# A change to a kernel

A Trainium2 kernel in raw Bass for eight cores. Each change is traced through the code before it is run; then its result is given, and at the end why.

## The inputs

From the reference program:

~~~python
D_MODEL = 1024
BATCH = 16
SEQ = 2048
DEPTH = 1
EPS = 1e-6
POOL_WINDOWS = (2, 4, 8, 16)
N_POOL_GROUPS = len(POOL_WINDOWS)
POOL_WIDTH = D_MODEL // 2
POOL_GC = POOL_WIDTH // N_POOL_GROUPS
HEAD_DIM = 64
N_Q_HEADS = (D_MODEL // 2) // HEAD_DIM
N_KV_HEADS = 2
GROUP = N_Q_HEADS // N_KV_HEADS
ATTN_WIDTH = N_Q_HEADS * HEAD_DIM
KV_WIDTH = N_KV_HEADS * HEAD_DIM
WINDOW = 128
BLOCK = 128
NEG_INF = -1e30
ROPE_THETA = 500000.0
ROT_DIM = HEAD_DIM // 4
N_BRANCHES = 2
GATE_WIDTH = N_BRANCHES * D_MODEL
IN_SPLITS = (POOL_WIDTH, POOL_WIDTH + ATTN_WIDTH, POOL_WIDTH + ATTN_WIDTH + KV_WIDTH,
             POOL_WIDTH + ATTN_WIDTH + 2 * KV_WIDTH)
IN_WIDTH = POOL_WIDTH + ATTN_WIDTH + 2 * KV_WIDTH + GATE_WIDTH
D_FF = 4 * D_MODEL
def setup_inputs(seed: int = 0) -> dict:
    key = jax.random.key(seed)
    ks = jax.random.split(key, 16)
    nrm = jax.random.normal
    f32 = jnp.float32
    def gain(k):
        return 1.0 + 0.1 * nrm(k, (DEPTH, D_MODEL), f32)
    return {
        "x": nrm(ks[0], (BATCH, SEQ, D_MODEL), f32),
        "g_mix_pre": gain(ks[1]),
        "w_in": nrm(ks[2], (DEPTH, D_MODEL, IN_WIDTH), f32) * D_MODEL ** -0.5,
        "b_in": 0.02 * nrm(ks[3], (DEPTH, IN_WIDTH), f32),
        "w_pool": nrm(ks[4], (DEPTH, N_POOL_GROUPS, POOL_GC, POOL_GC), f32) * POOL_GC ** -0.5,
        "pool_scale": 1.0 + 0.1 * nrm(ks[5], (DEPTH, POOL_WIDTH), f32),
        "attn_sinks": 0.5 * nrm(ks[6], (DEPTH, N_Q_HEADS), f32),
        "w_branch_pool": nrm(ks[7], (DEPTH, POOL_WIDTH, D_MODEL), f32) * POOL_WIDTH ** -0.5,
        "w_branch_attn": nrm(ks[8], (DEPTH, ATTN_WIDTH, D_MODEL), f32) * ATTN_WIDTH ** -0.5,
        "w_out": nrm(ks[9], (DEPTH, D_MODEL, D_MODEL), f32) * D_MODEL ** -0.5,
        "g_mix_post": gain(ks[10]),
        "g_mlp_pre": gain(ks[11]),
        "w_up": nrm(ks[12], (DEPTH, D_MODEL, D_FF), f32) * D_MODEL ** -0.5,
        "w_down": nrm(ks[13], (DEPTH, D_FF, D_MODEL), f32) * D_FF ** -0.5,
        "g_mlp_post": gain(ks[14]),
    }
~~~

## The kernel

This version passes the check below. Parts that the changes do not touch are left out, as marked.

~~~python
import contextlib
import numpy as np
import concourse.bass as bass
import concourse.mybir as mybir
from concourse.bass_utils import run_bass_kernel_spmd
F32 = mybir.dt.float32
BF16 = mybir.dt.bfloat16
I32 = mybir.dt.int32
AF = mybir.ActivationFunctionType
ALU = mybir.AluOpType
AX = mybir.AxisListType
NCORES = 8
# ... lines 13 to 16 left out
T = 512
NT = TOK_PER_CORE // T
LAST = NT - 1
EPS = 1e-6
ROPE_THETA = 500000.0
MAGIC = 12582912.0
# ... lines 23 to 30 stand in the diff
        self.known = known
        self.seen = {}
        self.value = {}
        self.sem = {}
    def inc(self, sem, *key, by=1):
        self.value[sem] = self.value.get(sem, 0) + by
        self.seen[(sem,) + key] = (sem, self.value[sem])
        return self.sem[sem], by
    def same(self, sem, *key, as_):
        self.seen[(sem,) + key] = self.seen[as_]
    def ge(self, sem, *key):
        name, value = self.known[(sem,) + key] if self.known is not None else ("c_dve", 1)
        return self.sem[name], value
def build_once(known):
    nc = bass.Bass("TRN2", target_bir_lowering=False, dynamic_dma_scratch_size=4096)
    es = contextlib.ExitStack()
    ev = Events(known)
    inc, same, ge = ev.inc, ev.same, ev.ge
# ... lines 49 to 52 left out
    w_u = din("w_u", [128, 8, 512])
    w_mix = din("w_mix", [8, 128, 3072])
    w_pool = din("w_pool", [128, 4, 128])
    w_out = din("w_out", [128, 8, 1024])
    w_up = din("w_up", [32, 128, 1024])
    w_down = din("w_down", [32, 128, 1024])
# ... lines 59 to 69 left out
    s_wup = scratch("s_wup", [32, 128, 1024], BF16)
    s_wdn = scratch("s_wdn", [32, 128, 1024], BF16)
# ... lines 72 to 83 left out
    def sb(name, shape, dt):
        t = at(name, shape, dt, place[0])
        place[0] = (end[0] + 31) // 32 * 32
        return t
    zone_up = place[0]
    wqkv = sb("wqkv", [128, 8, 768], BF16)
    wu = sb("wu", [128, 8, 512], BF16)
    xin = sb("xin", [128, 2, 1024], F32)
    htok = sb("htok", [128, 2, 1024], BF16)
    up = sb("up", [128, 4, 528], F32)
    ptmp = sb("ptmp", [128, 2, 528], F32)
# ... lines 95 to 101 stand in the diff
    vb = sb("vb", [128, 8, 128], BF16)
    place[0] = zone_up + 65536
    zone_mix = place[0]
    wmix = sb("wmix", [128, 8, 3072], BF16)
    zone_dn = zone_mix + 32768
    hT = sb("hT", [128, 3, 8, 512], BF16)
    wout = sb("wout", [128, 8, 1024], BF16)
# ... lines 109 to 131 left out
    maskp_i = sb("maskp_i", [128, 128], I32)
    maskc = sb("maskc", [128, 128], BF16)
    maskp = sb("maskp", [128, 128], BF16)
    wpool = sb("wpool", [128, 4, 128], BF16)
# ... lines 136 to 144 stand in the diff
    tmpc = sb("tmpc", [128, 16], F32)
    wup = at("wup", [128, 32, 8, 128], BF16, zone_up)
# ... lines 147 to 162 left out
    pa = es.enter_context(nc.psum_tensor("pa", [128, 1024], F32))
    pb = es.enter_context(nc.psum_tensor("pb", [128, 1024], F32))
    ps = es.enter_context(nc.psum_tensor("ps", [128, 2, 2, 256], F32))
    pt = es.enter_context(nc.psum_tensor("pt", [128, 512], F32))
    pv = es.enter_context(nc.psum_tensor("pv", [128, 512], F32))
    ps_bank = [ps[:, n, :, :].rearrange("p a b -> p (a b)") for n in range(2)]
    bank = [pa[:, 0:512], pa[:, 512:1024], pb[:, 0:512], pb[:, 512:1024], ps_bank[0], ps_bank[1], pt[:], pv[:]]
    def bank16(h):
        return bank[h].bitcast(BF16).rearrange("p (j n) -> p j n", j=8)
    pt16 = bank16(6)
    ps_alt = pa[:, :].rearrange("p (k g n) -> p k g n", k=2, g=2)
    tmpn = gt[:].rearrange("p a b n -> p a (b n)")
    diffs = (diff_even, diff_odd)
    wpoolf = gt[:, 0, 0, :].rearrange("p (g c) -> p g c", g=4)
# ... lines 177 to 183 stand in the diff
        ev.sem[name] = es.enter_context(nc.semaphore("d_" + name))
    PRE, POST, MLP, FF = range(4)
# ... lines 186 to 198 stand in the diff
        r0 = n * T + b * 128
        return slice(r0, r0 + 128)
    def x_buffer(n, b):
        return xres[:, b % 2, :] if n < 2 and b >= 2 else xin[:, b % 2, :]
    def x_loaded(n, b):
# ... lines 204 to 212 stand in the diff
        return 0 if t < LAST - 1 or (b + LAST - t) % 2 == 0 else 2
    def sync_program(sp):
        def const(out, in_, sem, key=""):
            with nc.allow_non_contiguous_dma(reason="small constant load"):
                sp.dma_start(out=out, in_=in_).then_inc(*inc(sem, key, by=16))
        def load_x(n, b):
            if n == 1 or n == 2 and b < 2:
                sp.wait_ge(*ge("h", n - 1, b))
            elif n >= 2:
                sp.wait_ge(*ge("h", *divmod(n * 4 + b - 2, 4)))
            sp.dma_start(out=x_buffer(n, b), in_=x_d[rows(n, b), :]).then_inc(*inc(x_loaded(n, b), n, b, by=16))
# ... lines 224 to 230 stand in the diff
            if n >= 3 and b == 0:
                sp.wait_ge(*ge("ga_mm", n - 3, 7))
            s = n % 3
            sp.dma_start_transpose(out=hT[:, s, :, b * 128:(b + 1) * 128], in_=h_d[rows(n, b), :]).then_inc(
                *inc("ht%d" % (s * 4 + b), n, b, by=16))
        def load_res(t, b):
            if t > 0 or b >= 2:
                before = divmod(t * 4 + b - 2, 4)
                sp.wait_ge(*ge("xs%d" % (b % 2), *before))
                sp.wait_ge(*ge("h2", *before))
            else:
                sp.wait_ge(*ge("h", 1, 2 + b))
            sp.dma_start(out=xres[:, b % 2, :], in_=x_d[rows(t, b), :]).then_inc(*inc("rl%d" % (b % 2), t, b, by=16))
        def store_x1(t, b):
            sp.wait_ge(*ge("x1", t, b))
            sp.dma_start(out=x1_d[rows(t, b), :], in_=xres[:, b % 2, :]).then_inc(*inc("xs%d" % (b % 2), t, b, by=16))
        def store_h2(t, b):
# ... lines 248 to 258 stand in the diff
            for b in range(4):
                sp.wait_ge(*ge("hs%d" % (b % 2), t, b))
                sp.dma_start_transpose(out=h2T[:, t % 2, :, b * 128:(b + 1) * 128], in_=h2_d[rows(t, b), :]).then_inc(
                    *inc("h2t%d" % ((t % 2) * 4 + b), t, by=16))
        load_x(0, 0)
        const(gpre[:], g_mix_pre.partition_broadcast(128), "c_gpre")
        for b in range(1, 4):
            load_x(0, b)
        const(bqkv[:], b_qkv.partition_broadcast(128), "c_qkv")
        const(bug[:], b_ug, "c_small", "bug")
        const(pscale[:], pool_scale, "c_small", "pscale")
        const(wpoolf, w_pool, "c_small", "wpool")
# ... lines 271 to 283 stand in the diff
            if t == LAST - 1:
# ... lines 285 to 287 left out
            if t == LAST:
                sp.wait_ge(*ge("pv_mm", LAST, 7))
                sp.wait_ge(*ge("diff", LAST, 3))
# ... lines 291 to 295 left out
            if t >= 1:
# ... lines 297 to 302 stand in the diff
            if t >= 1:
                store_h2(t - 1, 3)
                load_res(t, 1)
            if t == LAST:
                sp.wait_ge(*ge("ba_mm", LAST, 7))
# ... lines 308 to 318 stand in the diff
                if 0 <= t < LAST and b >= 2:
                    store_h2(t, b - 2)
                if t >= 0 and b >= 2:
                    load_res(t, b)
# ... lines 323 to 327 left out
        sp.wait_ge(*ge("mixn", LAST, 3))
        sp.dma_start(out=gpost2[:], in_=g_mlp_post.partition_broadcast(128)).then_inc(*inc("gpost2", by=16))
# ... lines 330 to 344 left out
        for t in range(NT):
# ... lines 346 to 349 left out
            for b in range(4):
                n = t * 4 + b
                sp.wait_ge(*ge("y", t, b))
                sp.dma_start(out=y_d[rows(t, b), :], in_=xb[:, n % 3, :]).then_inc(*inc("ys%d" % (n % 3), n, by=16))
# ... lines 354 to 357 left out
    def tensor_program(pe):
# ... lines 359 to 362 left out
            freed_by[h] = released
# ... lines 364 to 370 stand in the diff
                lhsT = hT[:, n % 3, k, b * 128:(b + 1) * 128]
                pe.matmul(pb[:, 0:512], lhsT=lhsT, rhs=wqkv[:, k, 0:512], start=k == 0, stop=k == 7)
# ... lines 373 to 379 stand in the diff
                m = pe.transpose(bank16(h)[:, k, :], htok[:, b % 2, k * 128:(k + 1) * 128], ident[:])
            m.then_inc(*inc("h_tr", n, b))
        def qk_transposes(n, b):
            take(6, "qkev", n, b, 1)
            pe.wait_ge(*ge("rope", n, b, 3))
            pe.wait_ge(*ge("qkvp", n, b, 2))
            for g in range(5):
                m = pe.transpose(pt16[:, g, :], qkb[:, b % 2, g * 128:(g + 1) * 128], ident[:])
            m.then_inc(*inc("qk_tr", n, b))
        def pool_in(n, c):
# ... lines 390 to 396 stand in the diff
                m = pe.matmul(bank[in_bank(n, c)], lhsT=wu[:, k, c * 128:(c + 1) * 128], rhs=hT[:, n % 3, k, :], start=k == 0, stop=k == 7)
            m.then_inc(*inc("u_mm", n, c))
        def fuse(fo):
            take(0, "fused", fo)
            if fo == 0:
                pe.wait_ge(*ge("c_dve", "wpool"))
            for g in range(4):
                m = pe.matmul(bank[0][:, g * 128:(g + 1) * 128], lhsT=wpool[:, g, :],
                              rhs=wmix[:, fo, 2048 + g * 128:2048 + (g + 1) * 128], start=True, stop=True)
            m.then_inc(*inc("fuse_mm", fo))
        def scores(a, hs):
            tb, h = divmod(hs, 2)
            gb = block(a, hs)
# ... lines 410 to 426 stand in the diff
        def prob_transposes(a, hs):
            take(6, "ptm", a, hs, 1)
            pe.wait_ge(*ge("pn", a, hs))
            for j in range(4):
                m = pe.transpose(pt16[:, j, :], pn[:, j, :], ident[:])
            m.then_inc(*inc("pt_mm", a, hs))
        def values(a, hs):
            h = hs % 2
            gb = block(a, hs)
            take(7, "yat", a, hs)
            pe.wait_ge(*ge("ptm", a, hs, 1))
            parts = ([(ptp, (gb - 1) % 8)] if gb > 0 else []) + [(ptc, gb % 8)]
            for n, (probs, ks) in enumerate(parts):
                for kv in range(2):
                    r0 = kv * 64
# ... lines 442 to 446 left out
        def gate(t, fo, i):
# ... lines 448 to 451 left out
            for k in range(8):
                c0 = (k * 2 + i) * 128
                m = pe.matmul(bank[2 + i], lhsT=wmix[:, fo, c0:c0 + 128], rhs=hT[:, t % 3, k, :], start=k == 0, stop=k == 7)
            m.then_inc(*inc(name + "_mm", t, fo))
        def branch(t, fo, i):
# ... lines 457 to 464 left out
            for c in range(4):
                c0 = 2048 + (i * 4 + c) * 128
# ... lines 467 to 483 left out
        pe.wait_ge(*ge("c_dve", "ident"))
# ... lines 485 to 490 left out
        for t in range(-1, NT):
            a, n = t + 1, t + 2
            for fo in range(8):
# ... lines 494 to 499 left out
                elif fo == 0:
# ... lines 501 to 506 stand in the diff
                if a < NT and fo > 0:
                    prob_transposes(a, fo - 1)
                if t >= 0:
                    gate(t, fo, 1)
                    branch(t, fo, 0)
# ... lines 512 to 519 stand in the diff
                if a < NT and b == 0:
                    prob_transposes(a, 7)
                if n < NT:
                    if t >= 0 and b > 0:
                        qk_transposes(n, b - 1)
# ... lines 525 to 530 left out
        for t in range(NT):
# ... lines 532 to 542 left out
            for b in range(4):
# ... lines 544 to 547 left out
                for j in range(32):
                    if b == 0:
                        pe.wait_ge(*ge("act", t, j))
                    if t == 0 and b == 0 and j % 4 == 0:
                        pe.wait_ge(*ge("wl%d" % (8 + j // 4)))
# ... lines 553 to 556 left out
    def scalar_program(sc):
        def pre_square(n, b):
# ... lines 559 to 570 stand in the diff
                sc.wait_ge(*ge("diff", n - 1, c))
                sc.wait_ge(*ge("halo", n - 1))
            sc.activation(out=up[:, c, 16:528], in_=bank[in_bank(n, c)], func=AF.Identity, bias=bug[:, c:c + 1]).then_inc(*inc("u", n, c))
        def qk_evict(n, b):
            gb = (n % 4) * 4 + b
            sc.wait_ge(*ge("qk_tr", n, b))
# ... lines 577 to 583 stand in the diff
            if fo >= 2:
                sc.wait_ge(*ge("merged", t, fo - 2))
            elif t > 0:
# ... lines 587 to 601 stand in the diff
            if a >= 2 and hs == 0:
                sc.wait_ge(*ge("ba_mm", a - 2, 7))
            sc.copy(out=yattn[:, a % 2, 2 * h:2 * h + 2, tb * 128:(tb + 1) * 128],
                    in_=pv[:, h * 256:(h + 1) * 256].rearrange("p (g q) -> p g q", g=2)).then_inc(*inc("yat", a, hs))
        def fuse(fo):
            sc.wait_ge(*ge("fuse_mm", fo))
            sc.copy(out=wmix[:, fo, 2048:2560], in_=bank[0]).then_inc(*inc("fused", fo))
        def post_square(t, b):
            sc.wait_ge(*ge("wo_mm", t, b))
            if b >= 2:
                sc.wait_ge(*ge("x1", t, b - 2))
            two = pa if wo_pair(t, b) == 0 else pb
            sc.activation(out=tmpn[:, b % 2, :], in_=two[:, :], func=AF.Square, scale=1.0 / 32.0,
                          accum_out=stat(POST, t, b, 0)).then_inc(*inc("postsq", t, b))
        def x1_square(t, b):
            sc.wait_ge(*ge("x1", t, b))
            if t > 0 or b >= 2:
                sc.wait_ge(*ge("hs%d" % (b % 2), *divmod(t * 4 + b - 2, 4)))
            sc.activation(out=h2b[:, b % 2, :], in_=xres[:, b % 2, :], func=AF.Square, scale=1.0 / 32.0,
                          accum_out=stat(MLP, t, b, 0)).then_inc(*inc("x1sq", t, b))
        for name, tab in (("sint", sint), ("cost", cost)):
            sc.wait_ge(*ge("c_dve", name))
            sc.activation(out=tab[:], in_=angt, func=AF.Sin).then_inc(*inc("c_act", name))
        for b in range(4):
            pre_square(0, b)
            if b > 0:
                copy_hT(0, b - 1)
        copy_hT(0, 3)
# ... lines 630 to 637 stand in the diff
                if fo == 0 and t > 0:
# ... lines 639 to 650 stand in the diff
                    fuse(fo)
# ... lines 652 to 654 left out
                    gate(t, fo, 1)
# ... lines 656 to 664 stand in the diff
                if 0 <= t < LAST and b > 0:
                    post_square(t, b - 1)
# ... lines 667 to 673 stand in the diff
                    values(a, 7)
                if 0 <= t < LAST and b > 0:
                    x1_square(t, b - 1)
        for t in range(NT):
            for j in range(32):
# ... lines 679 to 687 left out
                sc.activation(out=rl[:, (t * 32 + j) % 3, :], in_=bank[4 + j % 4], func=AF.Relu).then_inc(*inc("relu", t, j))
            for b in range(4):
# ... lines 690 to 695 left out
                sc.activation(out=tmp2[:, b % 2, :], in_=two[:, :], func=AF.Square, scale=1.0 / 32.0,
                              accum_out=stat(FF, t, b, 0)).then_inc(*inc("ffsq", t, b))
    def vector_program(ve):
        step = [0]
        def after(m):
            step[0] += 1
            m.then_inc(*inc("c_dve", step[0]))
            ve.wait_ge(*ge("c_dve", step[0]))
            return ("c_dve", step[0])
        def norm(n, b):
            ve.wait_ge(*ge("rs", PRE, n, b))
            if n == 0 and b == 0:
                ve.wait_ge(*ge("c_gpre", ""))
            ve.scalar_tensor_tensor(out=htok[:, b % 2, :], in0=x_buffer(n, b), scalar=stat(PRE, n, b, 2), in1=gpre[:],
                                    op0=ALU.mult, op1=ALU.mult).then_inc(*inc("h", n, b))
        def qkv(n, b):
            gb = (n % 4) * 4 + b
# ... lines 713 to 717 left out
            ve.tensor_tensor(out=vb[:, gb % 8, :], in0=pb[:, 640:768], in1=bqkv[:, 640:768], op=ALU.add).then_inc(*inc("qkvp", n, b, 0))
            if n > 0 or b >= 2:
                before = divmod(n * 4 + b - 2, 4)
                ve.wait_ge(*ge("rope", *before, 3))
                ve.wait_ge(*ge("qk_tr", *before))
            heads = pb[:, 0:640].rearrange("p (h d) -> p h d", h=10)
            bias = bqkv[:, 0:640].rearrange("p (h d) -> p h d", h=10)
            ve.tensor_tensor(out=qkrot[:, b % 2, :, :], in0=heads[:, :, 0:16], in1=bias[:, :, 0:16],
                             op=ALU.add).then_inc(*inc("qkvp", n, b, 1))
# ... lines 727 to 747 stand in the diff
                ve.wait_ge(*ge("pv_mm", *divmod(a * 8 + hs - 1, 8)))
            ve.tensor_tensor(out=ptp[:], in0=pt16[:, 0:4, :], in1=maskp[:].unsqueeze(1).broadcast_to([128, 4, 128]),
                             op=ALU.mult).then_inc(*inc("ptm", a, hs, 0))
            ve.tensor_tensor(out=ptc[:], in0=pt16[:, 0:4, :], in1=maskc[:].unsqueeze(1).broadcast_to([128, 4, 128]),
# ... lines 752 to 761 stand in the diff
                ve.wait_ge(*ge(mm, t, fo))
                g = gt[:, fo % 2, i, :]
                ve.scalar_tensor_tensor(out=g, in0=g, scalar=1.0, in1=bank[i], op0=ALU.add, op1=ALU.mult).then_inc(*inc("t12", t, fo, i))
        def post_gain(t, b):
            two = pa if wo_pair(t, b) == 0 else pb
            ve.wait_ge(*ge("postsq", t, b))
            if t == 0 and b == 0:
                ve.wait_ge(*ge("c_gains", ""))
            ve.tensor_tensor(out=tmpn[:, b % 2, :], in0=two[:, :], in1=gpost[:], op=ALU.mult).then_inc(*inc("mixn", t, b))
        def residual(t, b):
            ve.wait_ge(*ge("rs", POST, t, b))
            ve.wait_ge(*ge("mixn", t, b))
            ve.wait_ge(*ge("rl%d" % (b % 2), t, b))
            ve.scalar_tensor_tensor(out=xres[:, b % 2, :], in0=tmpn[:, b % 2, :], scalar=stat(POST, t, b, 2), in1=xres[:, b % 2, :],
                                    op0=ALU.mult, op1=ALU.add).then_inc(*inc("x1", t, b))
# ... lines 777 to 780 left out
        def pool_diff(a, gi):
            w = 2 ** (gi + 1)
            cur = ptmp[:, WIN_LAST[gi], :]
            ve.wait_ge(*ge("win", a, gi, gi))
            diffT = diffs[a % 2]
            if a > 1:
                ve.wait_ge(*ge("bp_mm", a - 2, 7))
            m = ve.scalar_tensor_tensor(out=diffT[:, gi, :], in0=cur[:, 16:528], scalar=1.0 / w, in1=up[:, gi, 16:528],
                                        op0=ALU.mult, op1=ALU.subtract)
            if a % 4 != 0:
                m.then_inc(*inc("diff", a, gi))
                return
            m.then_inc(*inc("win_d", a, gi, 0))
            ve.tensor_tensor(out=tmpc[:, 0:15], in0=cur[:, 16:31], in1=invc[:, gi, 0:15], op=ALU.mult).then_inc(*inc("win_d", a, gi, 1))
            ve.wait_ge(*ge("win_d", a, gi, 1))
            ve.tensor_tensor(out=diffT[:, gi, 0:15], in0=tmpc[:, 0:15], in1=up[:, gi, 16:31], op=ALU.subtract).then_inc(*inc("diff", a, gi))
            ve.wait_ge(*ge("diff", a, gi))
        after(ve.memset(negs[:], NEG))
        ve.wait_ge(*ge("c_pool", "ident"))
        same("c_dve", "ident", as_=after(ve.tensor_copy(out=ident[:], in_=identf)))
        ve.wait_ge(*ge("c_pool", "pos"))
        after(ve.tensor_copy(out=posf, in_=posi))
# ... lines 803 to 805 left out
        c1 = 6.28125
# ... lines 807 to 815 left out
            same("c_dve", name, as_=after(ve.tensor_scalar(out=angt, in0=angt, scalar1=3.1415925, scalar2=-3.1415925,
                                                           op0=ALU.min, op1=ALU.max)))
        for b in range(4):
            norm(0, b)
        ve.wait_ge(*ge("c_pool", "mask"))
        after(ve.tensor_copy(out=maskp_i[:], in_=maskf[:, 0, :]))
        after(ve.tensor_copy(out=maskp[:], in_=maskf[:, 1, :]))
        after(ve.tensor_scalar(out=maskc[:], in0=maskp[:], scalar1=-1.0, scalar2=1.0, op0=ALU.mult, op1=ALU.add))
        after(ve.tensor_scalar(out=nsin[:], in0=sint[:], scalar1=-1.0, scalar2=None, op0=ALU.mult))
        ve.wait_ge(*ge("c_pool", "inv"))
        for gi in range(4):
            after(ve.tensor_copy(out=invc[:, gi, :], in_=invi))
        for gi in range(4):
            after(ve.tensor_scalar(out=invc[:, gi, :], in0=invc[:, gi, :], scalar1=float(2 ** (gi + 1)), scalar2=None, op0=ALU.min))
        after(ve.reciprocal(out=invc[:], in_=invc[:]))
# ... lines 831 to 842 stand in the diff
                if t >= 0 and fo > 0:
                    merge(t, fo - 1)
                if a < NT:
# ... lines 846 to 873 stand in the diff
                if n < NT and t >= 0:
# ... lines 875 to 881 left out
        for t in range(NT):
            for j in range(32):
# ... lines 884 to 888 left out
                ve.wait_ge(*ge("relu", t, j))
# ... lines 890 to 892 left out
                ve.tensor_tensor(out=act[:, j, :], in0=r, in1=r, op=ALU.mult).then_inc(*inc("act", t, j))
            for b in range(4):
# ... lines 895 to 898 left out
                ve.scalar_tensor_tensor(out=tmp2[:, b % 2, :], in0=two[:, :], scalar=stat(FF, t, b, 2), in1=gpost2[:],
                                        op0=ALU.mult, op1=ALU.mult).then_inc(*inc("ffn", t, b))
# ... lines 901 to 908 stand in the diff
            po.tensor_scalar(out=stat(kind, t, b, 1), in0=stat(kind, t, b, 0), scalar1=eps, scalar2=None,
                             op0=ALU.add).then_inc(*inc("rs", kind, t, b, "sum"))
            po.wait_ge(*ge("rs", kind, t, b, "sum"))
            po.tensor_tensor(out=stat(kind, t, b, 2), in0=stat(kind, t, b, 1), in1=mhalf[:], op=ALU.pow).then_inc(*inc("rs", kind, t, b))
        def rope(n, b):
            gb = (n % 4) * 4 + b
            q = b % 2
            rot, ra, rb = qkrot[:, q, :, :], ropea[:, q, :, :], ropeb[:, q, :, :]
            po.wait_ge(*ge("qkvp", n, b, 1))
            po.tensor_tensor(out=ra.rearrange("p h (two d) -> p (h two) d", two=2), in0=rot.rearrange("p h (two d) -> p (h two) d", two=2),
                             in1=cost[:, gb, :].unsqueeze(1).broadcast_to([128, 20, 8]), op=ALU.mult).then_inc(*inc("rope", n, b, 0))
            po.tensor_tensor(out=rb[:, :, 0:8], in0=rot[:, :, 8:16], in1=nsin[:, gb, :].unsqueeze(1).broadcast_to([128, 10, 8]),
                             op=ALU.mult).then_inc(*inc("rope", n, b, 1))
            po.tensor_tensor(out=rb[:, :, 8:16], in0=rot[:, :, 0:8], in1=sint[:, gb, :].unsqueeze(1).broadcast_to([128, 10, 8]),
                             op=ALU.mult).then_inc(*inc("rope", n, b, 2))
# ... lines 924 to 928 left out
        def window(a, gi, st):
            src = up[:, gi, :] if st == 0 else ptmp[:, (WIN_FIRST[gi] + st - 1) % 2, :]
            dst = ptmp[:, (WIN_FIRST[gi] + st) % 2, :]
            sh = 2 ** st
            lo = 2 * sh - 1
            if st == 0:
                po.wait_ge(*ge("u", a, gi))
                if gi == 0:
                    po.wait_ge(*(ge("halo", a - 1) if a > 0 else ge("halo", "zero")))
                    if a > 0:
                        po.wait_ge(*ge("diff", a - 1, 3))
            else:
                po.wait_ge(*ge("win", a, gi, st - 1))
            if gi > 0 and st <= 1:
                po.wait_ge(*ge("diff", a, gi - 1))
            po.tensor_tensor(out=dst[:, lo:528], in0=src[:, lo:528], in1=src[:, lo - sh:528 - sh], op=ALU.add).then_inc(
                *inc("win", a, gi, st))
        def halo(a):
            for gi in range(4):
                po.wait_ge(*ge("diff", a, gi))
# ... lines 949 to 952 left out
        def prob_norm(a, hs):
# ... lines 954 to 971 stand in the diff
        po.wait_ge(*ge("c_pool", "onem"))
        po.affine_select(out=identf, in_=identf, pattern=[[-1, 128]], compare_op=ALU.is_equal, fill=0.0, base=0,
                         channel_multiplier=1).then_inc(*inc("c_pool", "ident"))
        po.affine_select(out=maskf[:, 0, :], in_=maskf[:, 0, :], pattern=[[1, 128]], compare_op=ALU.is_gt, fill=0.0, base=0,
                         channel_multiplier=-1).then_inc(*inc("c_pool", "mask0"))
        po.affine_select(out=maskf[:, 1, :], in_=maskf[:, 1, :], pattern=[[-1, 128]], compare_op=ALU.is_gt, fill=0.0, base=0,
                         channel_multiplier=1).then_inc(*inc("c_pool", "mask"))
        po.iota(posi, pattern=[[128, 16]], base=0, channel_multiplier=1).then_inc(*inc("c_pool", "pos"))
        po.iota(invi, pattern=[[1, 16]], base=1, channel_multiplier=0).then_inc(*inc("c_pool", "inv"))
# ... lines 981 to 999 stand in the diff
                if fo == 0 and t > 0:
# ... lines 1001 to 1017 stand in the diff
                merge(t, 7)
            if a < LAST:
                halo(a)
            for b in range(4):
                if t >= 0 and b > 0:
# ... lines 1023 to 1029 stand in the diff
        root(POST, LAST, 3, "postsq", 4.0 * EPS)
        root(MLP, LAST, 3, "x1sq", EPS)
        for t in range(NT):
            for b in range(4):
                root(FF, t, b, "ffsq", EPS)
                po.wait_ge(*ge("ffn", t, b))
                n = t * 4 + b
                po.wait_ge(*ge("xb%d" % (n % 3), t, b))
                po.tensor_tensor(out=xb[:, n % 3, :], in0=xb[:, n % 3, :], in1=tmp2[:, b % 2, :], op=ALU.add).then_inc(*inc("y", t, b))
# ... lines 1039 to 1088 left out
~~~

## The check

Each version is built for the chip and then run in the instruction-level simulator with its race detector on. The run must end, and the outputs must be finite and agree with the reference within bounds. A version can fail by a data race, a semaphore race, a deadlock, NaN or inf, wrong values, a read of memory that it has not written, or a refusal by the build. The simulator fills memory that was never written with NaN and refuses most reads of bytes that still belong to an earlier tile. The race detector takes semaphore waits and drains, with what follows from them, as order. Queue order serves between TensorE's matmuls and transposes, except in the row-tile case below; on another engine it does not order a compute instruction's write after an earlier compute instruction's read, whatever the distance. It also counts as data races, when nothing orders them, two engines on one PSUM bank and 32-partition quadrant, reads included; two matmuls from different row tiles of one tiling mode into one bank and quadrant; and two Pool instructions in which different Q7 cores both read or both write the same 16 partitions, the cores being counted from each operand's start partition. A wait on an engine's compute instruction covers its earlier compute instructions. Most reads of SBUF or PSUM bytes last written under another tensor's name are refused, padding included.

## Change 1, to the kernel above

~~~diff
--- before.py
+++ after.py
@@ -23,8 +23,8 @@
 NEG = -1e30
 ENGINE_EVENTS = (
     "qkv_mm", "u_mm", "gp_mm", "ga_mm", "bp_mm", "ba_mm", "s_mm", "pt_mm", "pv_mm", "qk_tr", "fuse_mm", "wo_mm", "up_mm", "dn_mm", "h_tr",
-    "presq", "hTc", "u", "qkev", "gp", "ga", "ex", "es", "yat", "fused", "postsq", "x1sq", "relu", "ffsq", "c_act",
-    "h", "qkvp", "cp", "mx", "nm", "nms", "ptm", "den", "rec", "t12", "mixn", "x1", "h2", "diff", "win_d", "act", "ffn", "c_dve",
+    "presq", "hTc", "u", "qkev", "gp", "ga", "sk", "ex", "yat", "fused", "postsq", "x1sq", "relu", "ffsq", "c_act",
+    "h", "qkvp", "cp", "mx", "nm", "ptm", "rec", "t12", "mixn", "x1", "h2", "diff", "win_d", "act", "ffn", "c_dve",
     "rs", "win", "halo", "pn", "merged", "rope", "y", "c_pool")
 class Events:
     def __init__(self, known):
@@ -95,7 +95,7 @@
     diff_even = sb("diff_even", [128, 4, 512], BF16)
     qT = sb("qT", [128, 4, 4, 128], BF16)
     kT = sb("kT", [128, 16 * 128], BF16)
-    prob = sb("prob", [128, 4, 128], F32)
+    prob = sb("prob", [128, 4, 132], F32)
     pn = sb("pn", [128, 4, 128], BF16)
     ptc = sb("ptc", [128, 4, 128], BF16)
     ptp = sb("ptp", [128, 4, 128], BF16)
@@ -136,9 +136,8 @@
     bug = sb("bug", [128, 20], F32)
     pscale = sb("pscale", [128, 4], F32)
     sink8 = sb("sink8", [128, 8], F32)
-    nsink8 = sb("nsink8", [128, 8], F32)
     stats = sb("stats", [128, 128], F32)
-    att = sb("att", [128, 2, 7, 4], F32)
+    att = sb("att", [128, 2, 4, 4], F32)
     invc = sb("invc", [128, 4, 16], F32)
     negs = sb("negs", [128, 1], F32)
     mhalf = sb("mhalf", [128, 1], F32)
@@ -177,7 +176,7 @@
     for name in ENGINE_EVENTS:
         ev.sem[name] = es.enter_context(nc.semaphore(name))
     dma_events = ["c_gpre", "c_qkv", "c_small", "c_gains", "w_qkv", "w_u", "w_out", "gpost2"]
-    dma_events += ["w_mix%d" % f for f in range(8)] + ["cast%d" % c for c in range(16)] + ["wl%d" % c for c in range(16)]
+    dma_events += ["w_mix%d" % f for f in range(8)] + ["cast%d" % c for c in range(32)] + ["wl%d" % c for c in range(16)]
     dma_events += ["xl0", "xl1", "xl2", "xl3", "hst0", "hst1", "rl0", "rl1", "xs0", "xs1", "hs0", "hs1", "xb0", "xb1", "xb2", "ys0", "ys1", "ys2"]
     dma_events += ["ht%d" % n for n in range(12)] + ["h2t%d" % n for n in range(8)]
     for name in dma_events:
@@ -186,13 +185,11 @@
     def stat(kind, t, b, n):
         c = ((kind * 2 + t % 2) * 4 + b) * 4 + n
         return stats[:, c:c + 1]
-    MX, NM, NMS, SUM, ES, DEN, REC = range(7)
+    MX, NM, SUM, REC = range(4)
     def small(hs, n):
         return att[:, hs % 2, n, :]
     def of_half(t8, h):
         return t8.rearrange("p (kv h g) -> p h kv g", kv=2, h=2)[:, h, :, :]
-    def four(ap):
-        return ap.rearrange("p (kv g) -> p kv g", kv=2)
     def block(a, hs):
         return (a % 4) * 4 + hs // 2
     def rows(n, b):
@@ -204,9 +201,14 @@
         return "xl%d" % (b if n < 2 else b % 2)
     def score_bank(a, hs):
         return 0 if a == 0 and hs % 2 == 1 else 4
-    def score_parts(a, hs):
-        s = ps_alt if score_bank(a, hs) == 0 else ps
-        return [s[:, :, :, c:c + 128].rearrange("p a b n -> p (a b) n") for c in (0, 128)]
+    def scores_of(a, hs):
+        return ps_alt if score_bank(a, hs) == 0 else ps
+    def score_part(a, hs, c0, c1):
+        return scores_of(a, hs)[:, :, :, c0:c1].rearrange("p a b n -> p (a b) n")
+    def key_columns(gb):
+        return slice((15 - gb) * 128, (16 - gb) * 128)
+    def h_bank(n, b):
+        return 4 + b if n == 0 else 2
     def in_bank(n, c):
         return c % 2 if n == 0 else 4 + c % 2
     def wo_pair(t, b):
@@ -224,7 +226,7 @@
         def norm_out(n, b):
             sp.wait_ge(*ge("h", n, b))
             sp.dma_start(out=h_d[rows(n, b), :], in_=htok[:, b % 2, :]).then_inc(*inc("hst%d" % (b % 2), n, b, by=16))
-            if n > 1 and n * 4 + b + 2 < NT * 4:
+            if n * 4 + b + 2 < NT * 4:
                 load_x(*divmod(n * 4 + b + 2, 4))
         def norm_back(n, b):
             sp.wait_ge(*ge("hst%d" % (b % 2), n, b))
@@ -248,11 +250,13 @@
             sp.wait_ge(*ge("h2", t, b))
             sp.dma_start(out=h2_d[rows(t, b), :], in_=h2b[:, b % 2, :]).then_inc(*inc("hs%d" % (b % 2), t, b, by=16))
         def load_up(c):
-            sp.wait_ge(*ge("cast%d" % c))
+            for half in range(2):
+                sp.wait_ge(*ge("cast%d" % (2 * c + half)))
             sp.dma_start(out=wup[:, 4 * c:4 * c + 4, :, :].rearrange("p j k n -> p j (k n)"),
                          in_=s_wup[4 * c:4 * c + 4].rearrange("j p n -> p j n")).then_inc(*inc("wl%d" % c, by=16))
         def load_dn(c):
-            sp.wait_ge(*ge("cast%d" % (8 + c)))
+            for half in range(2):
+                sp.wait_ge(*ge("cast%d" % (16 + 2 * c + half)))
             sp.dma_start(out=wdn[:, 4 * c:4 * c + 4, :],
                          in_=s_wdn[4 * c:4 * c + 4].rearrange("j p n -> p j n")).then_inc(*inc("wl%d" % (8 + c), by=16))
         def load_h2T(t):
@@ -271,13 +275,10 @@
         const(sink8[:], attn_sinks.partition_broadcast(128), "c_small")
         for b in range(4):
             load_x(1, b)
-        for b in range(4):
-            norm_out(1, b)
-            if b < 2:
-                load_x(2, b)
-            else:
-                load_res(0, b - 2)
-            norm_back(1, b)
+        for b in range(2):
+            load_x(2, b)
+        for b in range(2):
+            load_res(0, b)
         const(gpost[:], g_mix_post.partition_broadcast(128), "c_gains", "post")
         const(gpre2[:], g_mlp_pre.partition_broadcast(128), "c_gains")
         for t in range(-1, NT):
@@ -297,6 +298,10 @@
                 store_x1(t - 1, 3)
                 store_h2(t - 1, 2)
                 load_res(t, 0)
+            if t == 0:
+                for b in range(3):
+                    norm_out(2, b)
+                    norm_back(2, b)
             if 0 <= t and t + 2 < NT:
                 norm_out(t + 2, 3)
                 norm_back(t + 2, 3)
@@ -308,11 +313,11 @@
                 for c in range(5):
                     load_dn(c)
             for b in range(1, 4):
-                if t + 3 < NT:
+                if 0 <= t and t + 3 < NT:
                     norm_out(t + 3, b - 1)
                 if t >= 0:
                     store_x1(t, b - 1)
-                if t + 3 < NT:
+                if 0 <= t and t + 3 < NT:
                     norm_back(t + 3, b - 1)
                 if t == LAST:
                     store_h2(t, b - 1)
@@ -364,7 +369,7 @@
         def qkv(n, b):
             take(2, "qkvp", n, b, 2)
             take(3, "qkvp", n, b, 2)
-            pe.wait_ge(*(ge("hTc", n, b) if n == 0 else ge("ht%d" % (n % 3 * 4 + b), n, b)))
+            pe.wait_ge(*(ge("hTc", n, b) if n < 2 else ge("ht%d" % (n % 3 * 4 + b), n, b)))
             if n == 0 and b == 0:
                 pe.wait_ge(*ge("w_qkv"))
             for k in range(8):
@@ -373,7 +378,7 @@
                 m = pe.matmul(pb[:, 512:768], lhsT=lhsT, rhs=wqkv[:, k, 512:768], start=k == 0, stop=k == 7)
             m.then_inc(*inc("qkv_mm", n, b))
         def h_transposes(n, b):
-            h = 4 + b
+            h = h_bank(n, b)
             take(h, "hTc", n, b)
             pe.wait_ge(*ge("h", n, b))
             for k in range(8):
@@ -390,7 +395,7 @@
             take(in_bank(n, c), "u", n, c)
             if c == 0:
                 for b in range(1, 4):
-                    pe.wait_ge(*(ge("hTc", n, b) if n == 0 else ge("ht%d" % (n % 3 * 4 + b), n, b)))
+                    pe.wait_ge(*(ge("hTc", n, b) if n < 2 else ge("ht%d" % (n % 3 * 4 + b), n, b)))
                 if n == 0:
                     pe.wait_ge(*ge("w_u"))
             for k in range(8):
@@ -410,17 +415,17 @@
             f = score_bank(a, hs)
             take(f, "ex", a, hs, 3)
             take(f + 1, "ex", a, hs, 3)
-            s = ps_alt if f == 0 else ps
+            s = scores_of(a, hs)
             pe.wait_ge(*ge("qkev", a, tb, 1))
             for g2 in range(2):
                 for kv in range(2):
                     r0 = kv * 64
                     lhsT = qT[r0:r0 + 64, tb, 2 * h + g2, :]
                     if gb > 0:
-                        m = pe.matmul(s[:, kv, g2, :], lhsT=lhsT, rhs=kT[r0:r0 + 64, (gb - 1) * 128:(gb + 1) * 128],
+                        m = pe.matmul(s[:, kv, g2, :], lhsT=lhsT, rhs=kT[r0:r0 + 64, (15 - gb) * 128:(17 - gb) * 128],
                                       start=True, stop=True, tile_position=(r0, 0))
                     else:
-                        m = pe.matmul(s[:, kv, g2, 128:256], lhsT=lhsT, rhs=kT[r0:r0 + 64, 0:128],
+                        m = pe.matmul(s[:, kv, g2, 0:128], lhsT=lhsT, rhs=kT[r0:r0 + 64, key_columns(0)],
                                       start=True, stop=True, tile_position=(r0, 0))
                     if g2 == 1:
                         m.then_inc(*inc("s_mm", a, hs, kv))
@@ -501,6 +506,8 @@
                     for c in range(4):
                         pool_in(0, c)
                 if t < 0 and fo % 2 == 0:
+                    h_transposes(1, fo // 2)
+                elif t < 0:
                     qkv(1, fo // 2)
                 if a < NT and fo == 0:
                     qk_transposes(a, 3)
@@ -512,8 +519,8 @@
                     branch(t, fo, 1)
                 if a < NT and fo > 0:
                     values(a, fo - 1)
-                if t < 0 and fo in (1, 3, 5):
-                    qk_transposes(1, fo // 2)
+                if t < 0 and fo in (2, 4, 6):
+                    qk_transposes(1, fo // 2 - 1)
             for b in range(4):
                 if n < NT and t >= 0:
                     qkv(n, b)
@@ -559,12 +566,12 @@
             sc.wait_ge(*ge(x_loaded(n, b), n, b))
             if n > 0 or b >= 2:
                 before = divmod(n * 4 + b - 2, 4)
-                sc.wait_ge(*(ge("h_tr", *before) if before[0] < 1 else ge("hst%d" % (b % 2), *before)))
+                sc.wait_ge(*(ge("h_tr", *before) if before[0] < 2 else ge("hst%d" % (b % 2), *before)))
             sc.activation(out=htok[:, b % 2, :], in_=x_buffer(n, b), func=AF.Square, scale=1.0 / 32.0,
                           accum_out=stat(PRE, n, b, 0)).then_inc(*inc("presq", n, b))
         def copy_hT(n, b):
             sc.wait_ge(*ge("h_tr", n, b))
-            sc.copy(out=hT[:, n, :, b * 128:(b + 1) * 128], in_=bank16(4 + b)).then_inc(*inc("hTc", n, b))
+            sc.copy(out=hT[:, n, :, b * 128:(b + 1) * 128], in_=bank16(h_bank(n, b))).then_inc(*inc("hTc", n, b))
         def pool_in(n, c):
             sc.wait_ge(*ge("u_mm", n, c))
             if n > 0:
@@ -577,7 +584,7 @@
             if n > 0:
                 sc.wait_ge(*ge("s_mm", n - 1, 2 * b + 1, 1))
             sc.copy(out=qT[:, b, :, :], in_=pt16[:, 0:4, :]).then_inc(*inc("qkev", n, b, 0))
-            sc.copy(out=kT[:, gb * 128:(gb + 1) * 128], in_=pt16[:, 4, :]).then_inc(*inc("qkev", n, b, 1))
+            sc.copy(out=kT[:, key_columns(gb)], in_=pt16[:, 4, :]).then_inc(*inc("qkev", n, b, 1))
         def gate(t, fo, i):
             name = ("gp", "ga")[i]
             sc.wait_ge(*ge(name + "_mm", t, fo))
@@ -587,15 +594,20 @@
                 sc.wait_ge(*ge("x1", t - 1, 2 + fo))
             sc.activation(out=gt[:, fo % 2, i, :], in_=bank[2 + i], func=AF.Tanh, scale=0.5,
                           bias=bug[:, 4 + i * 8 + fo:5 + i * 8 + fo]).then_inc(*inc(name, t, fo))
+        def sink(a, hs):
+            sc.wait_ge(*ge("s_mm", a, hs, 0))
+            sc.wait_ge(*ge("s_mm", a, hs, 1))
+            if a == 0 and hs == 0:
+                sc.wait_ge(*ge("c_small", ""))
+            sc.activation(out=scores_of(a, hs)[:, :, :, 128:129].rearrange("p a b n -> p a (b n)"), in_=of_half(sink8[:], hs % 2),
+                          func=AF.Copy, scale=8.0).then_inc(*inc("sk", a, hs))
         def exps(a, hs):
             sc.wait_ge(*ge("nm", a, hs))
             if a > 0 or hs > 0:
                 sc.wait_ge(*ge("pn", *divmod(a * 8 + hs - 1, 8)))
             for j in range(4):
-                sc.activation(out=prob[:, j, :], in_=score_parts(a, hs)[1][:, j, :], func=AF.Exp, scale=0.125, bias=small(hs, NM)[:, j:j + 1],
-                              accum_out=small(hs, SUM)[:, j:j + 1]).then_inc(*inc("ex", a, hs, j))
-            sc.wait_ge(*ge("nms", a, hs))
-            sc.activation(out=small(hs, ES), in_=small(hs, NMS), func=AF.Exp).then_inc(*inc("es", a, hs))
+                sc.activation(out=prob[:, j, 0:129], in_=score_part(a, hs, 0, 129)[:, j, :], func=AF.Exp, scale=0.125,
+                              bias=small(hs, NM)[:, j:j + 1], accum_out=small(hs, SUM)[:, j:j + 1]).then_inc(*inc("ex", a, hs, j))
         def values(a, hs):
             tb, h = divmod(hs, 2)
             sc.wait_ge(*ge("pv_mm", a, hs))
@@ -630,8 +642,6 @@
         sc.wait_ge(*ge("c_dve", "consts"))
         for b in range(1, 4):
             qk_evict(0, b - 1)
-        pre_square(1, 0)
-        pre_square(1, 1)
         for t in range(-1, NT):
             a, n = t + 1, t + 2
             for fo in range(8):
@@ -639,12 +649,18 @@
                     post_square(t - 1, 3)
                 if fo == 1 and t > 0:
                     x1_square(t - 1, 3)
+                if a < NT:
+                    sink(a, fo)
+                if t < 0 and fo in (2, 4, 6):
+                    copy_hT(1, fo // 2)
                 if a < NT and fo >= 2:
                     values(a, fo - 2)
                 if 0 < a < NT and fo == 0:
                     qk_evict(a, 3)
                 if t < 0 and fo in EARLY_NORMS:
                     pre_square(*EARLY_NORMS[fo])
+                if t == 0 and fo in SQUARES_2:
+                    pre_square(2, SQUARES_2[fo])
                 if t >= 0:
                     gate(t, fo, 0)
                 if t == 0:
@@ -656,9 +672,10 @@
                 elif fo == 0:
                     for c in range(4):
                         pool_in(0, c)
+                    copy_hT(1, 0)
                     qk_evict(0, 3)
-                elif fo in (1, 3, 5):
-                    qk_evict(1, fo // 2)
+                elif fo in (2, 4, 6):
+                    qk_evict(1, fo // 2 - 1)
             if a < NT:
                 values(a, 6)
             for b in range(4):
@@ -667,7 +684,7 @@
                 if n < NT:
                     if t >= 0 and b > 0:
                         qk_evict(n, b - 1)
-                    if t < NT - 3 and (t >= 0 or b >= 2):
+                    if 0 <= t < NT - 3:
                         pre_square(t + 3, b)
                     pool_in(n, b)
                 if a < NT and b == 0:
@@ -727,21 +744,16 @@
             ve.tensor_tensor(out=qkb[:, b % 2, :].rearrange("p (h d) -> p h d", h=10)[:, :, 16:64], in0=heads[:, :, 16:64],
                              in1=bias[:, :, 16:64], op=ALU.add).then_inc(*inc("qkvp", n, b, 2))
         def score_max(a, hs):
-            h = hs % 2
             ve.wait_ge(*ge("s_mm", a, hs, 0))
             ve.wait_ge(*ge("s_mm", a, hs, 1))
             mask = maskp_i[:].unsqueeze(1).broadcast_to([128, 4, 128])
-            s_prev, s_cur = score_parts(a, hs)
-            data = s_prev if block(a, hs) > 0 else negs[:].unsqueeze(1).broadcast_to([128, 4, 128])
-            ve.copy_predicated(out=s_cur, mask=mask, data=data).then_inc(*inc("cp", a, hs))
+            data = score_part(a, hs, 128, 256) if block(a, hs) > 0 else negs[:].unsqueeze(1).broadcast_to([128, 4, 128])
+            ve.copy_predicated(out=score_part(a, hs, 0, 128), mask=mask, data=data).then_inc(*inc("cp", a, hs))
             ve.wait_ge(*ge("cp", a, hs))
-            ve.tensor_reduce(out=small(hs, MX), in_=s_cur, axis=AX.X, op=ALU.max).then_inc(*inc("mx", a, hs))
+            ve.wait_ge(*ge("sk", a, hs))
+            ve.tensor_reduce(out=small(hs, MX), in_=score_part(a, hs, 0, 129), axis=AX.X, op=ALU.max).then_inc(*inc("mx", a, hs))
             ve.wait_ge(*ge("mx", a, hs))
-            ve.scalar_tensor_tensor(out=four(small(hs, NM)), in0=four(small(hs, MX)), scalar=-0.125, in1=of_half(nsink8[:], h),
-                                    op0=ALU.mult, op1=ALU.min).then_inc(*inc("nm", a, hs))
-            ve.wait_ge(*ge("nm", a, hs))
-            ve.tensor_tensor(out=four(small(hs, NMS)), in0=four(small(hs, NM)), in1=of_half(sink8[:], h),
-                             op=ALU.add).then_inc(*inc("nms", a, hs))
+            ve.tensor_scalar(out=small(hs, NM), in0=small(hs, MX), scalar1=-0.125, scalar2=None, op0=ALU.mult).then_inc(*inc("nm", a, hs))
         def prob_parts(a, hs):
             ve.wait_ge(*ge("pt_mm", a, hs))
             if a > 0 or hs > 0:
@@ -752,10 +764,7 @@
                              op=ALU.mult).then_inc(*inc("ptm", a, hs, 1))
         def denominators(a, hs):
             ve.wait_ge(*ge("ex", a, hs, 3))
-            ve.wait_ge(*ge("es", a, hs))
-            ve.tensor_tensor(out=small(hs, DEN), in0=small(hs, SUM), in1=small(hs, ES), op=ALU.add).then_inc(*inc("den", a, hs))
-            ve.wait_ge(*ge("den", a, hs))
-            ve.reciprocal(out=small(hs, REC), in_=small(hs, DEN)).then_inc(*inc("rec", a, hs))
+            ve.reciprocal(out=small(hs, REC), in_=small(hs, SUM)).then_inc(*inc("rec", a, hs))
         def merge(t, fo):
             for i, (gate, mm) in enumerate((("gp", "bp_mm"), ("ga", "ba_mm"))):
                 ve.wait_ge(*ge(gate, t, fo))
@@ -831,12 +840,9 @@
         ve.wait_ge(*ge("c_small", ""))
         same("c_dve", "wpool", as_=after(ve.tensor_tensor(out=wpool[:], in0=wpoolf, in1=pscale[:].unsqueeze(2).broadcast_to([128, 4, 128]),
                                                           op=ALU.mult)))
-        after(ve.tensor_scalar(out=nsink8[:], in0=sink8[:], scalar1=-1.0, scalar2=None, op0=ALU.mult))
         same("c_dve", "consts", as_=after(ve.tensor_scalar(out=bug[:, 4:20], in0=bug[:, 4:20], scalar1=0.5, scalar2=None, op0=ALU.mult)))
         for b in range(4):
             qkv(0, b)
-        norm(1, 0)
-        norm(1, 1)
         for t in range(-1, NT):
             a, n = t + 1, t + 2
             for fo in range(8):
@@ -846,28 +852,32 @@
                     score_max(a, fo)
                 if fo == 0 and t > 0:
                     post_gain(t - 1, 3)
-                if t < 0 and fo % 2 == 0:
+                if t < 0 and fo % 2 == QKV_1_IN:
                     qkv(1, fo // 2)
+                if t < 0 and fo in EARLY_NORMS:
+                    norm(*EARLY_NORMS[fo])
+                if t < 0 and fo in FIRST_DIFF_AT:
+                    pool_diff(a, FIRST_DIFF_AT[fo])
                 if a < NT and fo > 0:
                     prob_parts(a, fo - 1)
                 if a < NT:
                     denominators(a, fo)
                 if fo == 0 and t > 0:
                     residual(t - 1, 3)
-                if a < NT and fo in DIFF_AT:
+                if 0 < a < NT and fo in DIFF_AT:
                     pool_diff(a, DIFF_AT[fo])
-                if t < 0 and fo in EARLY_NORMS:
-                    norm(*EARLY_NORMS[fo])
                 if fo == 2 and t > 0:
                     mlp_norm(t - 1, 2)
-                if fo == 4 and 0 <= t and t + 2 < NT:
+                if t == 0 and fo in NORMS_2:
+                    norm(2, NORMS_2[fo])
+                if fo == 4 and 0 < t and t + 2 < NT:
                     norm(t + 2, 3)
                 if fo == 5 and t > 0:
                     mlp_norm(t - 1, 3)
             if t >= 0:
                 merge(t, 7)
             for b in range(4):
-                if t < NT - 3 and (t >= 0 and b >= 1 or b == 3):
+                if 0 <= t < NT - 3 and b >= 1:
                     norm(t + 3, b - 1)
                 if 0 <= t < LAST and b > 0:
                     post_gain(t, b - 1)
@@ -901,8 +911,12 @@
     WIN_FIRST = (0, 1, 1, 0)
     WIN_LAST = (0, 0, 1, 1)
     WIN_AT = {0: ((0, 0),), 1: ((1, 0), (1, 1)), 2: ((2, 0), (2, 1)), 3: ((2, 2),), 4: ((3, 0), (3, 1)), 5: ((3, 2),), 6: ((3, 3),)}
-    EARLY_NORMS = {0: (1, 2), 2: (1, 3), 5: (2, 0), 7: (2, 1)}
+    EARLY_NORMS = {0: (1, 0), 1: (1, 1), 3: (1, 2), 5: (1, 3)}
     DIFF_AT = {0: 0, 1: 1, 3: 2, 6: 3}
+    QKV_1_IN = 1
+    FIRST_DIFF_AT = {1: 0, 2: 1, 4: 2, 7: 3}
+    SQUARES_2 = {0: 0, 1: 1, 3: 2, 4: 3}
+    NORMS_2 = {1: 0, 2: 1, 4: 2, 5: 3}
     def pool_program(po):
         def root(kind, t, b, sq, eps):
             po.wait_ge(*ge(sq, t, b))
@@ -954,18 +968,21 @@
             po.wait_ge(*ge("rec", a, hs))
             if a > 0 or hs > 0:
                 po.wait_ge(*ge("pt_mm", *divmod(a * 8 + hs - 1, 8)))
-            po.tensor_tensor(out=pn[:], in0=prob[:], in1=small(hs, REC).unsqueeze(2).broadcast_to([128, 4, 128]),
+            po.tensor_tensor(out=pn[:], in0=prob[:, :, 0:128], in1=small(hs, REC).unsqueeze(2).broadcast_to([128, 4, 128]),
                              op=ALU.mult).then_inc(*inc("pn", a, hs))
         def merge(t, fo):
             po.wait_ge(*ge("t12", t, fo, 1))
             if t > 0 and fo == 0:
                 po.wait_ge(*ge("wo_mm", t - 1, 3))
             po.tensor_tensor(out=merged[:, fo, :], in0=gt[:, fo % 2, 0, :], in1=gt[:, fo % 2, 1, :], op=ALU.add).then_inc(*inc("merged", t, fo))
+        def cast_mix(f):
+            po.dma_start(out=wmix[:, f, :], in_=w_mix[f]).then_inc(*inc("w_mix%d" % f, by=16))
         def cast_mlp(c):
-            src, dst = (w_up, s_wup) if c < 8 else (w_down, s_wdn)
-            c0 = (c % 8) * 4
-            po.dma_start(out=dst[c0:c0 + 4], in_=src[c0:c0 + 4]).then_inc(*inc("cast%d" % c, by=16))
+            src, dst = (w_up, s_wup) if c < 16 else (w_down, s_wdn)
+            c0 = (c % 16) * 2
+            po.dma_start(out=dst[c0:c0 + 2], in_=src[c0:c0 + 2]).then_inc(*inc("cast%d" % c, by=16))
         po.dma_start(out=wqkv[:], in_=w_qkv).then_inc(*inc("w_qkv", by=16))
+        po.dma_start(out=wu[:], in_=w_u).then_inc(*inc("w_u", by=16))
         po.memset(mhalf[:], -0.5).then_inc(*inc("c_pool", "mhalf"))
         po.memset(identf, 1.0).then_inc(*inc("c_pool", "one"))
         po.memset(maskf, 1.0).then_inc(*inc("c_pool", "onem"))
@@ -981,19 +998,10 @@
         po.memset(up[:, :, 0:16], 0.0).then_inc(*inc("halo", "zero"))
         for b in range(4):
             root(PRE, 0, b, "presq", EPS)
-            if b == 2:
-                po.dma_start(out=wu[:], in_=w_u).then_inc(*inc("w_u", by=16))
-        for f in range(4):
-            po.dma_start(out=wmix[:, f, :], in_=w_mix[f]).then_inc(*inc("w_mix%d" % f, by=16))
-        for f in range(4, 8):
-            po.dma_start(out=wmix[:, f, :], in_=w_mix[f]).then_inc(*inc("w_mix%d" % f, by=16))
-        po.dma_start(out=wout[:], in_=w_out).then_inc(*inc("w_out", by=16))
         po.wait_ge(*ge("c_dve", "consts"))
         po.wait_ge(*ge("c_act", "cost"))
         for b in range(4):
             rope(0, b)
-        root(PRE, 1, 0, "presq", EPS)
-        root(PRE, 1, 1, "presq", EPS)
         for t in range(-1, NT):
             a, n = t + 1, t + 2
             for fo in range(8):
@@ -1001,17 +1009,28 @@
                     root(POST, t - 1, 3, "postsq", 4.0 * EPS)
                 if t >= 0 and fo > 0:
                     merge(t, fo - 1)
-                if a < NT:
+                if 0 < a < NT:
                     for gi, st in WIN_AT.get(fo, ()):
                         window(a, gi, st)
                 if t < 0 and fo in EARLY_NORMS:
                     root(PRE, *EARLY_NORMS[fo], "presq", EPS)
-                if t < 0 and fo % 2 == 0:
+                if t == 0 and fo in SQUARES_2:
+                    root(PRE, 2, SQUARES_2[fo], "presq", EPS)
+                if t < 0 and fo % 2 == QKV_1_IN:
                     rope(1, fo // 2)
                 if a < NT:
                     prob_norm(a, fo)
-                if 0 <= t < 4 and 2 <= fo < 6:
-                    cast_mlp(4 * t + fo - 2)
+                if t < 0:
+                    for gi, st in WIN_AT.get(fo, ()):
+                        window(a, gi, st)
+                if t < 0 and fo % 2 == 0:
+                    cast_mix(fo // 2)
+                if t == 0 and fo < 4:
+                    cast_mix(4 + fo)
+                if t == 0 and fo == 5:
+                    po.dma_start(out=wout[:], in_=w_out).then_inc(*inc("w_out", by=16))
+                if 1 <= t and 1 <= fo < 7 and 6 * (t - 1) + fo - 1 < 32:
+                    cast_mlp(6 * (t - 1) + fo - 1)
                 if fo == 1 and t > 0:
                     root(MLP, t - 1, 3, "x1sq", EPS)
             if t >= 0:
@@ -1023,7 +1042,7 @@
                     root(POST, t, b - 1, "postsq", 4.0 * EPS)
                 if n < NT and t >= 0:
                     rope(n, b)
-                if t < NT - 3 and (t >= 0 or b >= 2):
+                if 0 <= t < NT - 3:
                     root(PRE, t + 3, b, "presq", EPS)
                 if t >= 0 and b > 0:
                     root(MLP, t, b - 1, "x1sq", EPS)
~~~

### Trace

1. The diff in order, without judgement.
 - Event list: `es`, `nms`, `den` go, `sk` is added.
 - `prob` grows to 132 columns. `nsink8` goes and `att` shrinks to four rows.
 - Casts go from 16 to 32 halves.
 - `score_part`, `key_columns` and `h_bank` are new.
 - SP: tile 1 loses its trip through `h_d`; tile 2 is stored in t = 0; `load_up` and `load_dn` wait on two casts each.
 - PE: tile 1 is transposed into bank 2; `kT` is read in reverse block order.
 - ACT: `sink` writes column 128 of the scores; `exps` covers 129 columns.
 - DVE: `score_max` uses the new columns and waits `sk`; `denominators` is a lone reciprocal; norms and diffs move.
 - Pool: windows, roots, `wmix` casts and MLP casts move.

2. `att` and `prob`. The indices are `MX, NM, SUM, REC = range(4)` and `att` is [128, 2, 4, 4], so all four fit. `prob[:, j, 0:129]` fits 132 columns, and `prob_norm` reads only `prob[:, :, 0:128]`, all written by `exps`. `prob` grows 64 bytes per partition inside its zone, while `nsink8` and three `att` rows give back more elsewhere. From the printed lines the zone's total is 64,960 bytes per partition, within its 65536.

3. `kT` order. `key_columns(gb)` is (15-gb)*128. For gb = 0 the block lies at 1920:2048, and the score matmul reads `key_columns(0)` into columns 0:128. For gb = 1 it reads 1792:2048: first 128 columns block 1, then block 0. For gb = 15 it reads 0:256: block 15, then 14. Current keys therefore land in score columns 0:128 and previous keys in 128:256. `copy_predicated` takes data from `score_part(a, hs, 128, 256)` and writes 0:128, which agrees.

4. Does the sink at column 128 destroy a score still needed? Column 128 is key 0 of the previous block. The mask comes from `pattern=[[1, 128]]`, `is_gt`, `channel_multiplier=-1`, so previous keys are taken where key - query > 0. Key 0 never satisfies that, so the value is not selected. `scale=8.0` with the later 0.125 restores the sink inside the exponential, and the maximum over 129 columns includes it. The arithmetic is intact, and `accum_out` over 129 columns gives the whole denominator. For gb = 0 no matmul writes column 128, but `sink` does, before the reduction waits `sk`.

5. Operand shapes of `sink`. The output view is [128, 2, 2] over (kv, g), and `of_half(sink8[:], hs % 2)` is [128, kv, g]. The data is fp32 and ScalarE may write 4-byte elements into PSUM. The matter closes for the hardware; the size-1 merge in the rearrange depends on the builder and is not judged.

6. What orders the `sink` write against the Vector engine's first access to the same scores? ACT runs `sc.wait_ge(*ge("s_mm", a, hs, 0))`, `sc.wait_ge(*ge("s_mm", a, hs, 1))`, at (0, 0) also `c_small`, then the activation into column 128 with `inc("sk", a, hs)`. DVE runs the same two `s_mm` waits, then `ve.copy_predicated(out=score_part(a, hs, 0, 128), ...)` with `inc("cp", a, hs)`. Only afterwards does it run `ve.wait_ge(*ge("sk", a, hs))`, which orders the reduction. ACT has no wait on `cp`, and DVE has no wait on `sk` before the copy.

7. First trip, a = 0, hs = 0: `score_bank` returns 4, so `ps` is used, banks 4 and 5, one per kv. `block` is 0, so the copy takes `negs` and writes columns 0:128 of both banks, all 128 partitions. `sink` writes column 128 in the same two banks and the same four quadrants. The columns differ, but the bank and quadrant agree. The PSUM page of the Trainium skill states that two engines accessing one bank and quadrant at once collide, disjoint columns included. At hs = 1 the same happens in `ps_alt`, banks 0 and 1.

8. A middle trip, a = 0, hs = 2: `block` is 1, so the copy's data is columns 128:256 and includes column 128 itself, which `sink` writes. That is a read and a write of the same bytes as well as one bank. The mask does not remove the read. At a = 3, hs = 7 (block 15) the picture is identical.

9. Could another wait carry the order? After `sink(a, fo)` ACT continues with values and gates, and `exps(a, fo)` waits `nm`, which is later than the write. Before `sink(a, fo)`, ACT can have waited only on events that precede `score_max(a, fo)`, since nothing ACT needs earlier depends on `cp(a, fo)`: `nm(a, fo - 1)` belongs to the previous half-step. On DVE, waits before `score_max(a, fo)` can cover `sink(a, fo - 1)` but not `sk(a, fo)`. Two engines released by the same `s_mm` values are unordered, and nothing closes this.

10. Schedule at t = -1. PE `h_transposes(1, 0)` needs `h(1, 0)`; DVE norms it at fo = 0 after `score_max(0, 0)`; the Pool root comes before `prob_norm`; ACT's square follows `sink`. `qkv(1, 0)` at fo = 1 needs `hTc(1, 0)`, copied at the end of ACT's fo = 0. `pool_diff(0, 0)` at fo = 1 needs `win(0, 0, 0)`, issued at Pool's fo = 0. `diff` 3 at fo = 7 needs `win(0, 3, 3)` from fo = 6. No cycle shows in the printed lines.

11. Casts. t = 1 to 6 with six per trip reach 32 indices at t = 6, fo = 2; `load_up(c)` waits casts 2c and 2c + 1, and `load_dn(c)` 16 + 2c and the next, matching c0 = (c % 16)*2 for two rows each. `wmix` 0-3 are cast at t = -1 and 4-7 at t = 0, each still with its own event.

12. Weighing. The key reversal, the sink arithmetic, the smaller `att` and the cast split hold. The `sink` write and `copy_predicated` share banks and quadrants on every half-step, with no semaphore between them, from the first score tile on. The detector goes by waits and not by timing, so a data race is the forecast, reported well before any output is compared.

Verdict before the run: it fails with a data race (chance of passing: 4 in 100).

### Result

The version failed with a data race.

~~~text
PsumBankConflict: PSUM bank conflict (core 0): Activation WRITE(ps) and the earlier DVE WRITE(ps) both use PSUM bank 4, partitions 0-31, and nothing orders them: the earlier instruction is DVE instruction #55 and engine Activation is only synchronized with DVE instructions through #51.
Prior Instruction I-13054 : DVE CopyPredicated out=[dt.float32@ps_set:[[1024, 128], [256, 4], [1, 128]]] in=[dt.int32@maskp_i_78_set:[[128, 128], [0, 4], [1, 128]], dt.float32@negs_88_set:[[1, 128], [0, 4], [0, 128]]]  update:S[cp]++1
Current Instruction I-10475 : ACT Activation out=[dt.float32@ps_set+128:[[1024, 128], [256, 4]]] in=[dt.float32@sink8_84_set:[[8, 128], [4, 2], [1, 2]], 0, 8, 0] func=ActivationFunctionType.Copy  update:S[sk]++1
~~~

## Trying a fix

Steps 6 to 9 of the trace found this. In the message, Activation I-10475 is `sink` writing `ps` column 128; I-13054, DVE #55, is the `copy_predicated` with `negs` of (0, 0). Both use bank 4, and ACT is ordered only through DVE #51. The repair must order these two.

~~~diff
--- before.py
+++ after.py
@@ -747,9 +747,9 @@
             ve.wait_ge(*ge("s_mm", a, hs, 0))
             ve.wait_ge(*ge("s_mm", a, hs, 1))
+            ve.wait_ge(*ge("sk", a, hs))
             mask = maskp_i[:].unsqueeze(1).broadcast_to([128, 4, 128])
             data = score_part(a, hs, 128, 256) if block(a, hs) > 0 else negs[:].unsqueeze(1).broadcast_to([128, 4, 128])
             ve.copy_predicated(out=score_part(a, hs, 0, 128), mask=mask, data=data).then_inc(*inc("cp", a, hs))
             ve.wait_ge(*ge("cp", a, hs))
-            ve.wait_ge(*ge("sk", a, hs))
             ve.tensor_reduce(out=small(hs, MX), in_=score_part(a, hs, 0, 129), axis=AX.X, op=ALU.max).then_inc(*inc("mx", a, hs))
             ve.wait_ge(*ge("mx", a, hs))
~~~

The wait on `sk` now precedes `copy_predicated`, so both Vector accesses follow the sink write. The copy may read the sink in column 128, but its mask is zero there. The wait only moves over the copy, and `cp` is not waited for by another engine in the printed lines, so no new cycle is expected. The next matmuls into the banks follow `ex`. A fault hidden in the moved schedule or casts is the remaining risk. Chance of passing: 86 in 100.

The patched version passed the check.

The pass confirms that with `sk` waited before `copy_predicated` nothing else in the changed schedule fails the check; the patched version was not run on a chip. The patch cures the fault: `sink` stays on ACT and no `wait_ge` is added, one only moves. It gives up the overlap of the `sink` write with the copy. A wait on `cp` in `sink` would have been another place to order the pair.

## Why change 1 failed

The deciding rule is the one step 7 takes from the PSUM page of the Trainium skill: two engines must not access one bank and quadrant at once, disjoint columns included. Before the change, ACT first touched a score tile in `exps`, behind `nm`, which follows the copy and the reduction on DVE.

A run on a chip could go wrong: the page reports that colliding ScalarE and VectorE accesses raise an error, and that such writes are mostly dropped, save one that collides only with a read. How often these two would overlap was not measured.

The trace in hindsight. The forecast was right. Steps 6 and 7 decided it, and step 9 closed other orderings; the message's "only through #51" confirms that for the reported pair. Step 8 holds too: `block` gives 3*4 + 7//2 = 15 at a = 3, hs = 7.

Step 4 carries the repair as well: the copy may now read the sink in column 128 because the mask never selects key 0, and the outputs of the patched version agreed with the reference.

Step 5 left the size-1 rearrange to the builder; the message prints the operand as `[[1024, 128], [256, 4]]`, so it built. Step 2's zone total can be formed from the printed lines; the failing version built, and the patched version leaves these sizes as they were and passed. That pass also bears out steps 10 and 11, which found no cycle and matching cast indices.

To carry over. When a new write from another engine goes into a PSUM bank and 32-partition quadrant that an existing instruction uses, check that a wait, directly or through other waits, orders the two whole accesses and does not merely stand before a later reader, even where the columns differ.
